# A change to a kernel

A Trainium2 kernel in raw Bass. Each change is traced through the code before it is run; then its result is given, and at the end why.

## The reference

~~~python
import math
import jax
import jax.numpy as jnp
from jax import lax
import numpy as np
D_MODEL = 1024
BATCH = 1
SEQ = 256
DEPTH = 1
D_MIX = D_MODEL
CONV_WIDTH = D_MIX // 2
CONV_GROUPS = 8
CONV_K = 3
GLA_WIDTH = D_MIX - CONV_WIDTH
GLA_HEADS = 4
GLA_DV = GLA_WIDTH // GLA_HEADS
GLA_DK = GLA_DV // 2
GLA_RANK = 16
GLA_NORMALIZER = 16.0
GLA_CHUNK = 64
N_EXPERTS = 32
TOP_K = 4
D_FF = D_MODEL
SWIGLU_LIMIT = 7.0
SWIGLU_ALPHA = 1.702
MOE_BLOCK = 256
RMS_EPS = 1e-5
D_IN = 3 * CONV_WIDTH + 2 * GLA_HEADS * GLA_DK + 2 * GLA_WIDTH + GLA_RANK
kernel_name = "hybrid_conv_gla_moe_block"
def rmsnorm(x, g):
    xf = x.astype(jnp.float32)
    y = xf * lax.rsqrt(jnp.mean(xf * xf, axis=-1, keepdims=True) + RMS_EPS)
    return (y * g.astype(jnp.float32)).astype(x.dtype)
def gla_chunked(q, k, v, log_a):
    bsz, nh, s, dk = q.shape
    dv = v.shape[-1]
    n = s // GLA_CHUNK
    q = q.reshape(bsz, nh, n, GLA_CHUNK, dk)
    k = k.reshape(bsz, nh, n, GLA_CHUNK, dk)
    v = v.reshape(bsz, nh, n, GLA_CHUNK, dv)
    b = jnp.cumsum(log_a.reshape(bsz, nh, n, GLA_CHUNK, dk), axis=3)
    b_last = b[..., -1:, :]
    q_dec = q * jnp.exp(b)
    k_dec = k * jnp.exp(-b)
    mask = jnp.tril(jnp.ones((GLA_CHUNK, GLA_CHUNK), dtype=bool))
    scores = jnp.where(mask, jnp.einsum('bhncd,bhnjd->bhncj', q_dec, k_dec), 0.0)
    o_intra = jnp.einsum('bhncj,bhnjv->bhncv', scores, v)
    kv = jnp.einsum('bhncd,bhncv->bhndv', k * jnp.exp(b_last - b), v)
    decay = jnp.exp(b_last[..., 0, :])
    def step(state, inp):
        dec, kv_n = inp
        return dec[..., None] * state + kv_n, state
    init = jnp.zeros((bsz, nh, dk, dv), q.dtype)
    _, s_before = lax.scan(step, init, (jnp.moveaxis(decay, 2, 0), jnp.moveaxis(kv, 2, 0)))
    s_before = jnp.moveaxis(s_before, 0, 2)
    o_inter = jnp.einsum('bhncd,bhndv->bhncv', q_dec, s_before)
    return (o_intra + o_inter).reshape(bsz, nh, s, dv)
def hybrid_mixer(h, w_in, conv_w, w_gk_up, b_gk_up, gla_norm_g, w_out):
    bsz, s, _ = h.shape
    sizes = [CONV_WIDTH, CONV_WIDTH, CONV_WIDTH, GLA_HEADS * GLA_DK, GLA_HEADS * GLA_DK,
             GLA_WIDTH, GLA_WIDTH, GLA_RANK]
    splits = [int(v) for v in np.cumsum(sizes)[:-1]]
    proj = h @ w_in
    u_h, gate_b, gate_c, q, k, v, g_out, gk_low = jnp.split(proj, splits, axis=-1)
    u = gate_c * u_h
    u_pad = jnp.pad(u, ((0, 0), (CONV_K - 1, 0), (0, 0)))
    conv = conv_w[0] * u_pad[:, 0:s]
    for i in range(1, CONV_K):
        conv = conv + conv_w[i] * u_pad[:, i:i + s]
    y_conv = gate_b * conv
    gk = gk_low @ w_gk_up + b_gk_up
    log_a = jax.nn.log_sigmoid(gk.astype(jnp.float32)) / GLA_NORMALIZER
    def heads(t, d):
        return t.astype(jnp.float32).reshape(bsz, s, GLA_HEADS, d).transpose(0, 2, 1, 3)
    o = gla_chunked(heads(q, GLA_DK) * (GLA_DK ** -0.5), heads(k, GLA_DK),
                    heads(v, GLA_DV), heads(log_a, GLA_DK))
    o = rmsnorm(o, gla_norm_g)
    o = o.transpose(0, 2, 1, 3).reshape(bsz, s, GLA_WIDTH).astype(h.dtype)
    y_gla = o * jax.nn.silu(g_out)
    return jnp.concatenate([y_conv, y_gla], axis=-1) @ w_out
def moe(h, w_router, b_router, w_gate_up, b_gate_up, w_down, b_down):
    bsz, s, d = h.shape
    t = bsz * s
    xf = h.reshape(t, d)
    logits = (xf @ w_router + b_router).astype(jnp.float32)
    top_v, top_i = lax.top_k(logits, TOP_K)
    gates = jax.nn.softmax(top_v, axis=-1).astype(h.dtype)
    tk = t * TOP_K
    e_flat = top_i.reshape(tk).astype(jnp.int32)
    tok_flat = jnp.repeat(jnp.arange(t, dtype=jnp.int32), TOP_K)
    gate_flat = gates.reshape(tk)
    counts = jnp.zeros((N_EXPERTS,), jnp.int32).at[e_flat].add(1)
    padded = ((counts + MOE_BLOCK - 1) // MOE_BLOCK) * MOE_BLOCK
    pad_end = jnp.cumsum(padded)
    pad_start = pad_end - padded
    grp_start = jnp.cumsum(counts) - counts
    order = jnp.argsort(e_flat, stable=True)
    e_sorted = e_flat[order]
    dest = pad_start[e_sorted] + (jnp.arange(tk, dtype=jnp.int32) - grp_start[e_sorted])
    n_rows = (-(-tk // MOE_BLOCK)) * MOE_BLOCK + N_EXPERTS * MOE_BLOCK
    n_blocks = n_rows // MOE_BLOCK
    row_tok = jnp.full((n_rows,), t, jnp.int32).at[dest].set(tok_flat[order])
    row_gate = jnp.zeros((n_rows,), h.dtype).at[dest].set(gate_flat[order])
    block_expert = jnp.minimum(
        jnp.searchsorted(pad_end, jnp.arange(n_blocks, dtype=jnp.int32) * MOE_BLOCK, side='right'),
        N_EXPERTS - 1).astype(jnp.int32)
    x_pad = jnp.concatenate([xf, jnp.zeros((1, d), xf.dtype)], axis=0)
    x_blocks = x_pad[row_tok].reshape(n_blocks, MOE_BLOCK, d)
    def expert_block(args):
        xb, eid = args
        gu = xb @ w_gate_up[eid] + b_gate_up[eid]
        gate = jnp.minimum(gu[:, :D_FF], SWIGLU_LIMIT)
        up = jnp.clip(gu[:, D_FF:], -SWIGLU_LIMIT, SWIGLU_LIMIT)
        glu = gate * jax.nn.sigmoid(gate * SWIGLU_ALPHA)
        return ((up + 1.0) * glu) @ w_down[eid] + b_down[eid]
    out = lax.map(expert_block, (x_blocks, block_expert)).reshape(n_rows, d)
    y = jnp.zeros((t + 1, d), h.dtype).at[row_tok].add(out * row_gate[:, None])[:t]
    return y.reshape(bsz, s, d)
def setup_inputs(seed: int = 0) -> dict:
    key = jax.random.key(seed)
    ks = jax.random.split(key, 17)
    f32 = jnp.float32
    def nrm(k, shape, scale):
        return jax.random.normal(k, shape, f32) * scale
    return {
        "x": nrm(ks[0], (BATCH, SEQ, D_MODEL), 1.0),
        "norm_mix_g": 1.0 + nrm(ks[1], (DEPTH, D_MODEL), 0.02),
        "w_in": nrm(ks[2], (DEPTH, D_MODEL, D_IN), D_MODEL ** -0.5),
        "conv_w": nrm(ks[3], (DEPTH, CONV_K, CONV_WIDTH), CONV_K ** -0.5),
        "w_gk_up": nrm(ks[4], (DEPTH, GLA_RANK, GLA_HEADS * GLA_DK), GLA_RANK ** -0.5),
        "b_gk_up": nrm(ks[5], (DEPTH, GLA_HEADS * GLA_DK), 0.1),
        "gla_norm_g": 1.0 + nrm(ks[6], (DEPTH, GLA_DV), 0.02),
        "w_out": nrm(ks[7], (DEPTH, D_MIX, D_MODEL), D_MIX ** -0.5),
        "norm_ffn_g": 1.0 + nrm(ks[8], (DEPTH, D_MODEL), 0.02),
        "w_router": nrm(ks[9], (DEPTH, D_MODEL, N_EXPERTS), D_MODEL ** -0.5),
        "b_router": nrm(ks[10], (DEPTH, N_EXPERTS), 0.01),
        "w_gate_up": nrm(ks[11], (DEPTH, N_EXPERTS, D_MODEL, 2 * D_FF), D_MODEL ** -0.5),
        "b_gate_up": nrm(ks[12], (DEPTH, N_EXPERTS, 2 * D_FF), 0.02),
        "w_down": nrm(ks[13], (DEPTH, N_EXPERTS, D_FF, D_MODEL), D_FF ** -0.5),
        "b_down": nrm(ks[14], (DEPTH, N_EXPERTS, D_MODEL), 0.02),
        "norm_final_g": 1.0 + nrm(ks[15], (D_MODEL,), 0.02),
    }
def reference(x, norm_mix_g, w_in, conv_w, w_gk_up, b_gk_up, gla_norm_g, w_out,
              norm_ffn_g, w_router, b_router, w_gate_up, b_gate_up, w_down, b_down,
              norm_final_g):
    for l in range(DEPTH):
        h = rmsnorm(x, norm_mix_g[l])
        x = x + hybrid_mixer(h, w_in[l], conv_w[l], w_gk_up[l], b_gk_up[l],
                             gla_norm_g[l], w_out[l])
        h = rmsnorm(x, norm_ffn_g[l])
        x = x + moe(h, w_router[l], b_router[l], w_gate_up[l], b_gate_up[l],
                    w_down[l], b_down[l])
    return rmsnorm(x, norm_final_g)
_drawn_inputs = setup_inputs
def setup_inputs(seed=0):
    import zlib
    import numpy as np
    out = dict(_drawn_inputs(seed))
    spreads = {}
    factors = {'gla_norm_g': 3.248,
     'b_router': 2.917,
     'b_gate_up': 6.225,
     'b_down': 7.204,
     'norm_final_g': 2.868}
    for name, (base, spread) in spreads.items():
        noise = np.random.default_rng([zlib.crc32(name.encode()), seed]).standard_normal(out[name].shape)
        drawn = base * np.exp(spread * noise) if base else spread * noise
        out[name] = jnp.asarray(drawn.astype(out[name].dtype))
    for name, factor in factors.items():
        out[name] = (out[name] * factor).astype(out[name].dtype)
    return out
~~~

## The kernel

This version passes the check below. Parts that the changes do not touch are left out, as marked.

~~~python
import numpy as np
import concourse.bass as bass
from concourse import mybir
from contextlib import ExitStack
P = 128
D = 1024
T = 256
TT = T // P
KT = D // P
CONV = 512
CT = CONV // P
TAPS = 3
# ... lines 13 to 19 left out
QUAD = 32
NORMALIZER = 16.0
E = 32
# ... lines 23 to 27 left out
SLOTS = 64
# ... lines 29 to 33 left out
COL_BGK, COL_GLA, COL_CONV, COL_FFN = 0, 2, 3, 3 + TAPS * CT
NCOLS = COL_FFN + KT
FIRST_KS = ((0, 1), (1, 2), (2, 4), (4, KT))
# ... lines 37 to 43 left out
RING = 12
# ... lines 45 to 53 left out
ITEM_CHUNKS = 6
HALF = 512
FREE = 11
ORDER = (FREE, 2, 3, 4, 5, 6, 7, 8, 9, 0, 1, 10)
IN_PARTS = {10: 2, 11: 2, 12: 4, 13: 4, 14: 2, 15: 2, 16: 2, 17: 2, 18: 2}
QUARTER = 256
EIGHTH = QUARTER // 2
BY_K = CHUNK // KT
HALVES = (0, 4 * BY_K, 8 * BY_K)
QUARTERS = (0, 2 * BY_K, 4 * BY_K, 6 * BY_K, 8 * BY_K)
PIECES = {(E - 1, 2): HALVES, (E - 1, 3): HALVES, (E - 2, 4): HALVES, (E - 2, 5): (0, 2 * BY_K, 4 * BY_K, 8 * BY_K),
          (E - 1, 4): QUARTERS, (E - 1, 5): QUARTERS}
PIECE_BY_PLACE = {(E - 1, 2): 1, (E - 2, 4): 1, (E - 2, 5): 2, (E - 1, 4): 3, (E - 1, 5): 3}
LAST = (E - 1) * ITEM_CHUNKS
SPARE = [ORDER[(LAST + ITEM_CHUNKS + j) % RING] for j in range(RING - ITEM_CHUNKS)]
# ... lines 69 to 82 left out
LOOP_FROM, LOOP_TO = 6, E - 4
MORE_PAIRS = [(LOOP_FROM - 1, 0), (LOOP_FROM - 1, 2), (LOOP_FROM - 1, 4), (LOOP_TO, 0), (LOOP_TO, 2), (LOOP_TO + 1, 0)]
PAIRED = range(LOOP_FROM, LOOP_TO)
FOURS_FROM, FOURS_TO = 14, 22
FOUR = 4
# ... lines 88 to 94 stand in the diff
class InLoop:
    def __init__(self, first, odd):
        self.first, self.odd = first, odd
def number(it):
    return it.first + it.odd if isinstance(it, InLoop) else it
# ... lines 100 to 103 left out
def loads_by_chunk():
    slots = [1, 2, 1, 1, 1, 1, 0, 0, 0, 0, 0, 0]
    made = []
    for g, (it, j) in enumerate(LOAD_ORDER):
        if (it, j) in PIECES:
# ... lines 109 to 126 left out
def build(nc, x, x_cols, cols_in, w_qk, w_in, w_gk_down, w_gk_up, w_out, w_router, b_router, w_expert, w_fours, b_gate_up, w_down_last, b_down, norm_final_g, out):
# ... lines 128 to 133 left out
    ds = bass.ds
# ... lines 135 to 137 left out
    with ctx:
        def sem(name):
            return ctx.enter_context(nc.semaphore(name))
        def at(name, shape, offset, dt=f32):
            return nc.alloc_sbuf_tensor_at(name, shape, dt, offset=LOW + offset)
        def row(names, offset, limit):
            made = []
            for name, shape, dt in names:
                made.append(at(name, shape, offset, dt))
                offset += -(-4 * int(np.prod(shape[1:])) // 32) * 32
            assert offset <= limit, (names[0][0], offset, limit)
            return made
        def slot_at(i):
            return KEPT + ORDER.index(i) * SLOT_BYTES
        def slot_end(i):
            return slot_at(i) + SLOT_BYTES
        ring_four = [at(f"ring{i}", [P, FOUR * CHUNK], KEPT + FOUR * i * SLOT_BYTES) for i in range(RING // FOUR)]
        ring_pair = [ring_four[i // 2][:, i % 2 * 2 * CHUNK:(i % 2 + 1) * 2 * CHUNK] for i in range(RING // 2)]
# ... lines 156 to 171 stand in the diff
             ("rank1", [P, TT, E], f32), ("table", [1, 2 * TABLE], i32),
             ("cols", [P, NCOLS], f32), ("ss", [P, TT], f32),
             ("ss3", [P, 5], f32), ("rest", [P, 4], f32), ("root", [P, TT], f32), ("var", [P, TT], f32), ("lnv", [P, TT], f32), ("rstd", [P, TT], f32), ("tmp2", [P, TT], f32),
# ... lines 175 to 178 left out
        spread_at = 20480 + 1024
        before_at = spread_at + 2048 + 1024
# ... lines 181 to 188 stand in the diff
        h2 = at("h2", [P, TT, KT, P], 16384)
        wr_g, parts_sb, ident4 = row((
            ("wr_g", [P, KT, E], f32), ("parts_sb", [P, P], f32), ("ident4", [P, E], f32)), bias_at, bias_at + 2048)
# ... lines 192 to 227 left out
        assert SLOT_BYTES // 2 + 2048 >= 4 * (GPAD + KT * T)
        g_mix = g_h[:, 0:KT]
        h_t = g_h[:, GPAD:GPAD + KT * T].rearrange("p (k t) -> p k t", k=KT)
# ... lines 231 to 242 stand in the diff
        y2 = [ctx.enter_context(nc.psum_tensor(f"y{t}", [P, 2, HALF], f32)) for t in range(TT)]
        bank += [y2[t][:, n, :] for t in range(TT) for n in range(2)]
        y_ps = [[bank[4 + 2 * t + n] for n in range(2)] for t in range(TT)]
        s_x = [sem(f"x{t}_loaded") for t in range(TT)]
        s_xc = [sem(f"x_columns{i}_loaded") for i in range(len(FIRST_KS))]
# ... lines 248 to 252 left out
        s_bdn = sem("down_biases_loaded")
        s_gfin = sem("g_final_loaded")
        s_slot = [sem(f"slot{i}_loaded") for i in range(RING)]
        s_used = sem("chunk_used")
# ... lines 257 to 313 left out
        s_lg = sem("logits_ready")
# ... lines 315 to 326 left out
        s_gtk = sem("gates_t_ready")
        s_p0 = sem("first_p_row_ready")
        s_p = sem("p_row_ready")
        s_xg = sem("x_gathered")
# ... lines 331 to 334 left out
        s_xr = sem("x_row_ready")
        s_xT = sem("x_turned")
        s_xt = sem("x_t_ready")
        s_pt = sem("p_transposed")
        s_ptk = sem("p_t_ready")
# ... lines 340 to 347 left out
        s_dn = sem("down_ready")
        s_z = sem("z_ready")
        s_y = sem("item_added")
        s_piece = {(it, j): [s_slot[expert_slot(it, j)] if PIECE_BY_PLACE.get((it, j)) == p else sem(f"item{it}_chunk{j}_piece{p}_loaded")
# ... lines 352 to 357 left out
        s_gb = sem("g_final_broadcast")
        s_gbk = sem("g_final_ready")
# ... lines 360 to 406 left out
        def piece_loaded(it, j, p):
            return expert_loaded(it, j) if PIECE_BY_PLACE.get((it, j)) == p else 16
# ... lines 409 to 417 left out
        def _(sp):
# ... lines 419 to 448 left out
            def load_fours():
                with sp.Fori(0, (FOURS_TO - FOURS_FROM) // 2) as two:
                    for i in range(RING // FOUR):
                        chunks = [(InLoop(FOURS_FROM, n // ITEM_CHUNKS), n % ITEM_CHUNKS) for n in range(FOUR * i, FOUR * (i + 1))]
                        sp.wait_ge(s_used, two * RING + (FOURS_FROM * ITEM_CHUNKS + FOUR * (i + 1) - RING))
                        sp.dma_start(ring_four[i][:, :], w_fours[ds(two, 1), i].rearrange("e p n -> p (e n)")).then_inc(
                            s_slot[expert_slot(*chunks[0])], 16)
                        for at, j in chunks[1:]:
                            sp.sem_inc(s_slot[expert_slot(at, j)], 16)
            def load_loop(begin, end):
                with sp.Fori(begin, end, 2) as first:
                    for odd in range(2):
                        for i in range(ITEM_CHUNKS // 2):
                            sp.wait_ge(s_used, first * ITEM_CHUNKS + (odd * ITEM_CHUNKS + 2 * i + 1 - RING + 1))
                            at = InLoop(first, odd)
                            sp.dma_start(ring_pair[odd * ITEM_CHUNKS // 2 + i][:, :],
                                         w_expert[ds(first + odd, 1), i].rearrange("e p n -> p (e n)")).then_inc(
                                             s_slot[expert_slot(at, 2 * i)], 16)
                            sp.sem_inc(s_slot[expert_slot(at, 2 * i + 1)], 16)
            def load_biases():
                sp.wait_ge(s_parts, 1)
# ... lines 470 to 479 stand in the diff
                    load_biases()
                if it in PAIRED:
                    if g == LOOP_FROM * ITEM_CHUNKS:
# ... lines 483 to 486 left out
                if (it, j) in MORE_PAIRS:
                    sp.wait_ge(s_used, g - RING + 2)
                    sp.dma_start(ring_pair[it % 2 * ITEM_CHUNKS // 2 + j // 2][:, :], w_expert[it, j // 2]).then_inc(
                        s_slot[expert_slot(it, j)], 16)
                    sp.sem_inc(s_slot[expert_slot(it, j + 1)], 16)
# ... lines 492 to 627 left out
        def _(act_e):
# ... lines 629 to 752 left out
            for f in range(2):
                act_e.wait_ge((s_xg_a, s_xg)[f], 1)
                act_e.copy(x_row[:, f * 256:(f + 1) * 256], bank[FIRST_ROWS[f]][:, f * 256:(f + 1) * 256]).then_inc((s_xr_a, s_xr)[f], 1)
            act_e.preload_act_table_set("sigmoid_and_others")
            def keep_gathered(it):
                act_e.wait_ge(s_xg, it + 1)
                act_e.copy(x_row[:, :], bank[3][:, :]).then_inc(s_xr, 1)
            def keep_p_t(it):
                act_e.wait_ge(s_pt, it + 1)
                act_e.copy(p_t_of(it)[:, :], bank[3][:, 0:T]).then_inc(s_ptk, 1)
            def keep_gate_up(it, h):
                act_e.wait_ge(s_used, used_after(it, 2 * h + 1))
                act_e.copy(gu_sb[:, h, :], bank[h][:, :]).then_inc(s_guk, 1)
# ... lines 766 to 775 stand in the diff
                if isinstance(it, int) and it == 0:
# ... lines 777 to 791 stand in the diff
                for h in range(2):
                    keep_gate_up(b, h)
# ... lines 794 to 800 stand in the diff
                c = slice(h * QUARTER, (h + 1) * QUARTER)
                act_e.activation(junk, y2[t][:, :, c], ACT.Square,
                                 accum_out=ssh[:, h, t:t + 1]).then_inc(done, 1)
            def last_item():
                act_e.preload_act_table_set("natural_log_exp_and_others")
                act_e.wait_ge(s_dnl, 1)
                act_e.copy(z[:, 0:QUARTER], bank[1][:, 0:QUARTER]).then_inc(s_zl, 1)
                act_e.wait_ge(s_yl, 2)
                squares(0, 0, s_sq, gu_sb[:, 0, :])
                act_e.wait_ge(s_xg2, 1)
# ... lines 811 to 833 stand in the diff
                act_e.wait_ge(s_xgx, 1)
                squares(0, 1, s_sqx, gu_b[:, :, :, :])
                act_e.wait_ge(s_xgx, 2)
            act_e.wait_ge(s_y, 4 * (E - 1) + 2)
            squares(1, 0, s_sq, gu_sb[:, 0, :])
            act_e.wait_ge(s_y, 4 * (E - 1) + 4)
            squares(1, 1, s_sq, x_t[:, :, :])
            def scale(t, c0, c1):
                act_e.activation(y_out[:, t, c0:c1], y_out[:, t, c0:c1], ACT.Copy, scale=rstd[:, t:t + 1]).then_inc(s_fin1, 1)
# ... lines 843 to 849 left out
        def _(dve):
# ... lines 851 to 1172 left out
            dve.tensor_scalar(var[:, 1:2], ss3[:, 4:5], 1.0 / D, rest[:, 2:3], ALU.mult, ALU.add).then_inc(s_tot, 1)
            place_and_rank(0)
            dve.wait_ge(s_lg, 2)
# ... lines 1176 to 1180 left out
            dve.sem_inc(s_lgk, 1)
# ... lines 1182 to 1184 left out
            link(dve.reciprocal(ngt[:, :], ngt[:, :]))
            dve.tensor_tensor(gates[:, :, :], ex[:, :, :],
# ... lines 1187 to 1195 stand in the diff
                    ins = dve.tensor_scalar(p_gate[:, t, :], slots2, rank1[:, t, ds(e, 1)],
# ... lines 1197 to 1207 stand in the diff
                dve.tensor_tensor(x_t[:, :, :].rearrange("p (a f) s -> p a f s", a=2)[:, :, f, :],
                                  bank[(2, 4)[i]][:, 0:256].rearrange("p (f a s) -> p a f s", f=2, a=2),
                                  cols[:, COL_FFN:COL_FFN + KT].rearrange("p (a f s) -> p a f s", a=2, s=1)[:, :, f, :]
                                  .broadcast_to([P, 2, 2, SLOTS]), ALU.mult).then_inc((s_xt_a, s_xt)[i], 1)
            dve.tensor_copy(gates4[:, :, :, :], gates[:, :, :].rearrange("p t (a e) -> p t a e", a=1)
                            .broadcast_to([P, TT, SPLITS, E])).then_inc(s_gtk, 1)
            place_gates(0, slot1[:, :])
            dve.wait_ge(s_gt, 1)
            dve.tensor_copy(gates_t[:, :, :], bank[6][:, 0:T].rearrange("e (t p) -> e t p", t=TT)).then_inc(s_gtk, 1)
# ... lines 1217 to 1239 left out
            def activate_half(it, e, h):
# ... lines 1241 to 1243 left out
                dve.tensor_tensor(gu_b[:, :, :, :],
                                  bank[2][:, :].rearrange("p (f a s) -> p a f s", a=2, f=4),
                                  bias_t[:, :, 4 * h:4 * h + 4, ds(e, 1)]
                                  .broadcast_to([P, 2, 4, SLOTS]), ALU.add).then_inc(s_gur, 1)
# ... lines 1248 to 1252 left out
                dve.scalar_tensor_tensor(out=gu_b[:, 1, :, :], in0=gu_b[:, 1, :, :], scalar=1.0,
                                         in1=gu_b[:, 0, :, :], op0=ALU.add, op1=ALU.mult).then_inc(s_um, 1)
                dve.wait_ge(s_sig, it * 2 + (h + 1))
# ... lines 1256 to 1267 stand in the diff
                    place_extras()
                if isinstance(it, int) and it == FILL_AT:
# ... lines 1270 to 1281 stand in the diff
            def times_g(h, t, done):
                def part(x):
                    return x.rearrange("p (a n) -> p a n", a=2)[:, :, h * QUARTER:(h + 1) * QUARTER]
# ... lines 1285 to 1298 stand in the diff
            times_g(0, 1, s_xg2)
            dve.wait_ge(s_sq, 1)
# ... lines 1301 to 1336 left out
        def _(pe):
            mm = nc.tensor.matmul
# ... lines 1339 to 1360 left out
            def multiply_turned(acc, w, h, first, last):
                for k in range(4):
                    ins = mm(acc.rearrange("p a n -> p (a n)"), h[:, k, :], w[:, k, :], start=first and k == 0, stop=last and k == 3,
                             skip_group_check=True)
# ... lines 1365 to 1612 left out
            mm(bank[5][:, 0:E], before[:, :], chosen[:, 0, :], start=True, stop=True).then_inc(s_rk, 1)
# ... lines 1614 to 1621 left out
            mm(bank[5][:, E:2 * E], before[:, :], chosen[:, 1, :], start=False, stop=True).then_inc(s_rk, 1)
# ... lines 1623 to 1625 left out
            for t in range(TT):
                ins = mm(bank[7][0:E, 256:257], chosen[:, t, :], ones[:, 0:1], start=t == 0, stop=t == TT - 1)
# ... lines 1628 to 1634 stand in the diff
            def turn_first():
                for i in range(2):
                    pe.wait_ge((s_xr_a, s_xr)[i], 1)
                    for f in range(2 * i, 2 * i + 2):
                        ins = nc.tensor.transpose(bank[(2, 4)[i]][:, f % 2 * P:(f % 2 + 1) * P], x_row[:, f * P:(f + 1) * P], ident[:, :])
                    ins.then_inc((s_xT_a, s_xT)[i], 1)
            def turn_gates4():
                pe.wait_ge(s_gtk, 2)
# ... lines 1643 to 1660 left out
            def start_sums():
                pe.wait_ge(s_gtk, 3)
                pe.wait_ge(s_bdn, 16)
                for t in range(TT):
                    for nn in range(2):
                        i = 2 * t + nn
                        mm(y_ps[t][nn][:, :], gates_t[i * E:(i + 1) * E, t, :], bdn[i * E:(i + 1) * E, :],
                           start=False, stop=False, skip_group_check=True, tile_position=(i * E, 0))
# ... lines 1669 to 1672 left out
            def gate_up(it, j, ks):
                h = j // 2
                w = weights(it, j)
                in_pieces = isinstance(it, int) and (it, j) in PIECES
                if 0 in ks and not in_pieces:
                    pe.wait_ge(s_slot[expert_slot(it, j)], expert_loaded(it, j))
                for kk in ks:
                    if in_pieces and kk % 2 == 0:
                        pe.wait_ge(s_piece[it, j][kk // 2], piece_loaded(it, j, kk // 2))
                    k = 4 * (j % 2) + kk
# ... lines 1683 to 1689 stand in the diff
                            ins.then_inc(s_quarter, 1)
                    elif isinstance(it, int) and kk == 1 and (it == 0 or (it, j) == (1, 0)):
# ... lines 1692 to 1721 stand in the diff
                    pe.wait_ge(s_gur, number(it) * 2 + h)
                for f in range(4):
                    ins = nc.tensor.transpose(bank[2][:, f * P:(f + 1) * P], gu_sb[:, h, f * P:(f + 1) * P], ident[:, :])
                ins.then_inc(s_gu, 1)
            def turn_gates(it):
                pe.wait_ge(s_p, number(it) + 1)
                for t in range(TT):
                    ins = nc.tensor.transpose(bank[3][:, t * P:(t + 1) * P], p_gate[:, t, :], ident[:, :])
                ins.then_inc(s_pt, 1)
            def gather_next(it):
# ... lines 1732 to 1751 stand in the diff
                else:
                    pe.wait_ge(s_xt, number(it) + 1)
# ... lines 1754 to 1787 stand in the diff
                             start=True, stop=True)
                ins.then_inc(s_gb, 1)
            def down_half(it, h, ks):
                w = ring[expert_slot(it, 4 + h)][:, :].rearrange("p (k a n) -> p k a n", k=KT, a=2)
                for k in ks:
                    if k * BY_K in PIECES[it, 4 + h]:
                        p = PIECES[it, 4 + h].index(k * BY_K)
                        pe.wait_ge(s_piece[it, 4 + h][p], piece_loaded(it, 4 + h, p))
# ... lines 1796 to 1820 left out
            def products_last_two():
# ... lines 1822 to 1838 stand in the diff
                turn(b, 0)
# ... lines 1840 to 1845 left out
                pe.wait_ge(s_ptk, b + 1)
                down_half(a, 1, range(2))
                pe.wait_ge(s_za, 1)
                scatter_half(a, 0, None)
# ... lines 1850 to 1856 stand in the diff
                down_half(b, 0, range(4, KT)).then_inc(s_dnl, 1)
# ... lines 1858 to 1861 left out
                down_eighth(1, range(KT)).then_inc(s_dn, 1)
                pe.wait_ge(s_sq, 2)
# ... lines 1864 to 1878 stand in the diff
            with pe.If(n > E):
                with pe.Fori(E, n) as it:
                    pe.wait_ge(s_p, it + 1)
# ... lines 1882 to 1888 stand in the diff
    col0 = {UU: 0, BB: CONV, CC: 2 * CONV, QK: 3 * CONV, VV: 4 * CONV, GG: 5 * CONV}
# ... lines 1890 to 1896 left out
    first = [np.concatenate([g_mix, columns[:, 0:FIRST_KS[0][1] * T]], axis=1)]
    laid["x_cols"] = np.concatenate([b.reshape(-1) for b in first + [columns[:, k0 * T:k1 * T] for k0, k1 in FIRST_KS[1:]]])
    down = np.zeros((P, KT, QUAD), w.dtype)
# ... lines 1900 to 1938 left out
~~~

## The check

Each version is built for the chip and then run in the instruction-level simulator with its race detector on. The run must end, and the outputs must be finite and agree with the reference within bounds. A version can fail by a data race, a semaphore race, a deadlock, NaN or inf, wrong values, a read of memory that it has not written, or a refusal by the build. The simulator fills memory that was never written with NaN and refuses most reads of bytes that still belong to an earlier tile. The race detector takes semaphore waits and drains, with what follows from them, as order. Queue order serves between TensorE's matmuls and transposes, except in the row-tile case below; on another engine it does not order a compute instruction's write after an earlier compute instruction's read, whatever the distance. It also counts as data races, when nothing orders them, two engines on one PSUM bank and 32-partition quadrant, reads included; two matmuls from different row tiles of one tiling mode into one bank and quadrant; and two Pool instructions in which different Q7 cores both read or both write the same 16 partitions, the cores being counted from each operand's start partition. A wait on an engine's compute instruction covers its earlier compute instructions. Most reads of SBUF or PSUM bytes last written under another tensor's name are refused, padding included.

## Change 1, to the kernel above

~~~diff
--- before.py
+++ after.py
@@ -88,7 +88,7 @@
 assert LOOP_FROM < FOURS_FROM < FOURS_TO < LOOP_TO and (FOURS_FROM - LOOP_FROM) % 2 == 0 and (FOURS_TO - FOURS_FROM) % 2 == 0
 assert RING % FOUR == 0
 PE_FROM, PE_TO = 2, E - 2
-COUNT_AT, FILL_AT, SPREAD_AT = 4, 5, 12
+COUNT_AT, FILL_AT = 4, 5
 assert LOOP_FROM % 2 == 0 and (LOOP_TO - LOOP_FROM) % 2 == 0 and RING == 2 * ITEM_CHUNKS
 assert PE_FROM <= COUNT_AT and FILL_AT == COUNT_AT + 1 < LOOP_FROM and COUNT_AT % 2 == 0
 assert PE_FROM % 2 == 0 and PE_TO % 2 == 0
@@ -156,16 +156,17 @@
         ring = [ring_pair[ORDER.index(i) // 2][:, ORDER.index(i) % 2 * CHUNK:(ORDER.index(i) % 2 + 1) * CHUNK] for i in range(RING)]
         xs = at("x_sb", [P, TT, D], 0)
         y_t = at("y_t", [P, KT, T], 8192)
-        gu_sb, x_t, p_row, p_gate = row((("gu_sb", [P, 2, HALF], f32), ("x_t", [P, KT, SLOTS], f32),
-                                         ("p_row", [P, TT, SLOTS], f32), ("p_gate", [P, TT, P], f32)), 8192, 16384)
+        gu_sb, x_pair = row((("gu_sb", [P, 2, HALF], f32), ("x_pair", [P, KT, 2, SLOTS], f32)), 8192, 16384)
+        x_t = at("x_t", [P, KT, SLOTS], 12288)
+        bdn = at("bdn", [P, HALF], 14336)
         x_row = at("x_row", [P, HALF], 8192)
         z = at("z", [P, HALF], 8192 + 2048)
         gates4 = at("gates4", [P, TT, SPLITS, E], 8192 + 2048)
         act, gu_b = row((("act", [P, F // P, SLOTS], f32), ("gu_b", [P, 2, 4, SLOTS], f32)), 16384, 20480)
-        (p_t, bdn, gates_t, before, chosen, big_four, spare, hot, bias_t, ident, ones, slot1, gates, rank1, table,
+        (p_t, p_rows, p_gate, gates_t, before, chosen, big_four, spare, hot, bias_t, ident, ones, slot1, gates, rank1, table,
          cols, ss, ss3, rest, root, var, lnv, rstd, tmp2, eps_c, one_c, n_items, cnt, more, block_c, boff_c, exp_c, place, extra1,
          n_f, ngt, ssh, minus_half) = row((
-             ("p_t", [P, T], f32), ("bdn", [P, HALF], f32), ("gates_t", [P, TT, P], f32),
+             ("p_t", [P, T], f32), ("p_rows", [P, TT, 2, SLOTS], f32), ("p_gate", [P, TT, P], f32), ("gates_t", [P, TT, P], f32),
              ("before", [P, P], f32), ("chosen", [P, TT, E], f32), ("big_four", [P, TT, 2 * TOP], f32), ("spare", [P, TT, 8], f32),
              ("hot", [E, BLOCKS - 1, EXTRA], f32), ("bias_t", [P, 2, F // P, E], f32), ("ident", [P, P], f32),
              ("ones", [P, P], f32), ("slot1", [P, P], f32), ("gates", [P, TT, E], f32),
@@ -181,8 +182,7 @@
         bias_at = before_at + 512 + 256 + 2 * 64 + 192
         gates_at = bias_at + 2048 + 3 * 512
         table_at = gates_at + 2 * 256
-        assert spread_at + 4 * D <= bias_at
-        g_bc = at("g_bc", [P, D], spread_at)
+        p_row = p_rows[:, :, 0, :]
         g8 = at("g8", [KT, P], before_at)
         table_f = at("table_f", [1, 2 * TABLE], table_at)
         br_bc = at("br_bc", [P, E], gates_at)
@@ -231,12 +231,22 @@
         y_out = at("y_out", [P, TT, D], slot_at(SPARE[0]))
         slot1x = at("slot1x", [P, BLOCKS, P], slot_at(SPARE[0]) + 12288)
         act_last = at("act_last", [P, F // P, SLOTS], slot_at(SPARE[0]) + 14336)
-        x_t_last = at("x_t_last", [P, KT, SLOTS], slot_at(SPARE[1]))
+        g_bc = at("g_bc", [P, D], slot_at(SPARE[1]) + 4096)
         p_t_last = at("p_t_last", [P, T], slot_at(SPARE[1]) + 2048)
         def act_of(it):
             return act_last if isinstance(it, int) and it == E - 1 else act
-        def x_t_of(it):
-            return x_t_last if isinstance(it, int) and it == E - 1 else x_t
+        def x_columns(it, k):
+            if isinstance(it, InLoop):
+                return x_pair[:, k, it.odd, :]
+            if isinstance(it, int) and it >= PE_TO:
+                return x_pair[:, k, it - PE_TO, :]
+            return x_t[:, k, :]
+        def turned_rows(it):
+            return it + 1 if isinstance(it, int) else it + (1 - PE_TO)
+        def down_done(it, h, extra=False):
+            if isinstance(it, int) and it >= PE_TO:
+                return PE_TO + it + 1
+            return number(it) * 2 + (h - 1 if extra else h + 1)
         def p_t_of(it):
             return p_t_last if isinstance(it, int) and it == E - 1 else p_t
         bank = [ctx.enter_context(nc.psum_tensor(f"bank{i}", [P, 512], f32)) for i in range(4)]
@@ -470,10 +480,10 @@
                 sp.dma_start(early[:, :], w_expert[2, 0][:, CHUNK + 3 * CHUNK // 4:2 * CHUNK]).then_inc(s_early, 16)
                 sp.wait_ge(s_prod, SECOND + PRODUCTS)
                 load(1, 4, 1, slice(0, CHUNK // 4))
-                sp.wait_ge(s_lg, 2)
-                sp.dma_start(bdn[:, :], b_down).then_inc(s_bdn, 16)
                 sp.wait_ge(s_p0, 3)
                 sp.dma_start(bias_t[:, :, :, :], b_gate_up.rearrange("p (a f e) -> p a f e", a=2, f=F // P)).then_inc(s_bias, 16)
+                sp.wait_ge(s_gtk, 1)
+                sp.dma_start(bdn[:, :], b_down).then_inc(s_bdn, 16)
             for g in [0, 1, 2, 6, 7, 3, 4, 5, 8, 9, 10, 11] + list(range(12, len(LOAD_ORDER))):
                 it, j = LOAD_ORDER[g]
                 if g == RING:
@@ -766,10 +776,12 @@
             def sigmoid(it, h):
                 act_e.wait_ge(s_gl, it * 2 + (h + 1))
                 act_e.activation(act_of(it)[:, 4 * h:4 * h + 4, :], gu_b[:, 0, :, :], ACT.Sigmoid, scale=ALPHA).then_inc(s_sig, 1)
-            def keep_z(it):
-                act_e.wait_ge(s_dn, it + 1)
-                act_e.copy(z[:, :], bank[0][:, :]).then_inc(s_z, 1)
-            def evacuate(it, following):
+            def keep_z(it, extra):
+                for h in range(2):
+                    c = slice(h * QUARTER, (h + 1) * QUARTER)
+                    act_e.wait_ge(s_dn, down_done(it, h, extra))
+                    act_e.copy(z[:, c], bank[h][:, 0:QUARTER]).then_inc(s_z, 1)
+            def evacuate(it, extra=False):
                 keep_p_t(it)
                 keep_gate_up(it, 0)
                 sigmoid(it, 0)
@@ -777,15 +789,14 @@
                     act_e.wait_ge(s_gt, 1)
                 keep_gate_up(it, 1)
                 sigmoid(it, 1)
-                if following is not None:
-                    keep_gathered(following)
-                keep_z(it)
+                if isinstance(it, int) and it == 0:
+                    keep_gathered(1)
+                keep_z(it, extra)
             def evacuate_last_two():
                 a, b = E - 2, E - 1
                 keep_p_t(a)
                 keep_gate_up(a, 0)
                 sigmoid(a, 0)
-                keep_gathered(b)
                 keep_gate_up(a, 1)
                 sigmoid(a, 1)
                 keep_p_t(b)
@@ -794,7 +805,7 @@
                     sigmoid(b, h)
                 act_e.wait_ge(s_dna, 1)
                 act_e.copy(z[:, 0:QUARTER], bank[0][:, 0:QUARTER]).then_inc(s_za, 1)
-                act_e.wait_ge(s_dn, a + 1)
+                act_e.wait_ge(s_dn, down_done(a, 0))
                 act_e.copy(z[:, QUARTER:HALF], bank[3][:, 0:QUARTER]).then_inc(s_z, 1)
                 last_item()
             def squares(h, t, done, junk):
@@ -811,23 +822,23 @@
                 squares(0, 1, s_sq, x_t[:, :, :])
                 act_e.wait_ge(s_dna, 2)
                 act_e.copy(z[:, QUARTER:QUARTER + EIGHTH], bank[0][:, 0:EIGHTH]).then_inc(s_za, 1)
-                act_e.wait_ge(s_dn, E)
+                act_e.wait_ge(s_dn, down_done(E - 1, 0))
                 act_e.copy(z[:, QUARTER + EIGHTH:HALF], bank[2][:, 0:EIGHTH]).then_inc(s_z, 1)
             for it in range(LOOP_FROM):
-                evacuate(it, it + 1)
+                evacuate(it)
                 if it == COUNT_AT:
                     act_e.wait_ge(s_pref, 1)
                     act_e.dma_start(g8[:, :], norm_final_g.rearrange("(k p) -> k p", p=P)).then_inc(s_gfin, 16)
             act_e.wait_ge(s_items, 1)
             n = act_e.value_load(n_items[0:1, 0:1], min_val=E, max_val=E + EXTRA)
             with act_e.Fori(LOOP_FROM, E - 2) as it:
-                evacuate(it, it + 1)
+                evacuate(it)
             evacuate_last_two()
             with act_e.If(n > E):
                 act_e.preload_act_table_set("sigmoid_and_others")
                 with act_e.Fori(E, n) as it:
                     keep_gathered(it)
-                    evacuate(it, None)
+                    evacuate(it, True)
                     act_e.wait_ge(s_y, it * 4 + 4)
                 act_e.preload_act_table_set("natural_log_exp_and_others")
                 squares(0, 0, s_sqx, act[:, :, :])
@@ -1187,9 +1198,9 @@
                               ngt[:, :].rearrange("p (t a) -> p t a", a=1).broadcast_to([P, TT, E]), ALU.mult).then_inc(s_gtk, 1)
             dve.wait_ge(s_gtk, 1)
             dve.wait_ge(s_p0, 2 * TT)
-            def place_rows(e, slots):
+            def place_rows(e, slots, odd=0):
                 for t in range(TT):
-                    dve.tensor_scalar(p_row[:, t, :], slots, rank1[:, t, ds(e, 1)], rstd[:, t:t + 1],
+                    dve.tensor_scalar(p_rows[:, t, odd, :], slots, rank1[:, t, ds(e, 1)], rstd[:, t:t + 1],
                                       ALU.is_equal, ALU.mult)
             def place_gates(e, slots2):
                 for t in range(TT):
@@ -1197,11 +1208,18 @@
                                             gates[:, t, ds(e, 1)], ALU.is_equal, ALU.mult)
                 ins.then_inc(s_p, 1)
             def keep_turned(it):
-                dve.wait_ge(s_xT, it + 1)
+                dve.wait_ge(s_xT, turned_rows(it))
                 g = cols[:, COL_FFN:COL_FFN + KT].rearrange("p (a f s) -> p a f s", a=2, s=1)
-                dve.tensor_tensor(x_t_of(it)[:, :, :].rearrange("p (a f) s -> p a f s", a=2),
+                dve.tensor_tensor(x_t[:, :, :].rearrange("p (a f) s -> p a f s", a=2),
                                   bank[3][:, :].rearrange("p (f a s) -> p a f s", f=4, a=2),
                                   g.broadcast_to([P, 2, 4, SLOTS]), ALU.mult).then_inc(s_xt, 1)
+            def keep_pair(it):
+                for h in range(2):
+                    dve.wait_ge(s_xg, it + (2 + h))
+                    dve.tensor_tensor(x_pair[:, 4 * h:4 * h + 4, :, :].rearrange("p k o s -> p k (o s)"),
+                                      bank[3][:, :].rearrange("p (k s) -> p k s", k=4),
+                                      cols[:, COL_FFN + 4 * h:COL_FFN + 4 * h + 4].rearrange("p (k s) -> p k s", s=1)
+                                      .broadcast_to([P, 4, P]), ALU.mult).then_inc(s_xt, 1)
             for i in range(2):
                 dve.wait_ge((s_xT_a, s_xT)[i], 1)
                 f = slice(2 * i, 2 * i + 2)
@@ -1256,12 +1274,15 @@
                 dve.wait_ge(s_um, it * 2 + (h + 1))
                 dve.tensor_tensor(act_of(it)[:, 4 * h:4 * h + 4, :], act_of(it)[:, 4 * h:4 * h + 4, :], gu_b[:, 1, :, :],
                                   ALU.mult).then_inc(s_av, 1)
-            def place_next(it):
+            def place_next(it, odd):
                 dve.wait_ge(s_pt, it + 1)
-                place_rows(it + 1, slot1[:, 0:SLOTS])
+                if isinstance(it, int) and it < PE_FROM:
+                    place_rows(it + 1, slot1[:, 0:SLOTS])
+                if not isinstance(it, int) or 0 < it < PE_TO:
+                    place_rows(it + 2, slot1[:, 0:SLOTS], odd)
                 place_gates(it + 1, slot1[:, :])
-            def activate(it):
-                place_next(it)
+            def activate(it, odd):
+                place_next(it, odd)
                 if isinstance(it, int) and it == 0:
                     dve.wait_ge(s_moved, 2)
                 if isinstance(it, int) and it == COUNT_AT:
@@ -1270,12 +1291,17 @@
                     keep_table()
                 for h in range(2):
                     activate_half(it, it, h)
-                keep_turned(it + 1)
+                if isinstance(it, int) and it == 0:
+                    keep_turned(1)
+                if odd:
+                    keep_pair(it)
             def activate_last_two():
                 a, b = E - 2, E - 1
-                place_next(a)
+                place_next(a, 0)
                 activate_half(a, a, 0)
-                keep_turned(b)
+                for h in range(2):
+                    dve.wait_ge(s_gb, h + 1)
+                    dve.tensor_copy(g_bc[:, h * HALF:(h + 1) * HALF], bank[3][:, :]).then_inc(s_gbk, 1)
                 activate_half(a, a, 1)
                 for h in range(2):
                     activate_half(b, b, h)
@@ -1285,14 +1311,11 @@
                 dve.tensor_tensor(part(y_out[:, t, :]), y2[t][:, :, h * QUARTER:(h + 1) * QUARTER], part(g_bc[:, :]),
                                   ALU.mult).then_inc(done, 1)
             for it in range(LOOP_FROM):
-                activate(it)
+                activate(it, it % 2)
             n = dve.value_load(n_items[0:1, 0:1], min_val=E, max_val=E + EXTRA)
-            with dve.Fori(LOOP_FROM, E - 2) as it:
-                for h in range(2):
-                    with dve.If(it == SPREAD_AT + h):
-                        dve.wait_ge(s_gb, h + 1)
-                        dve.tensor_copy(g_bc[:, h * HALF:(h + 1) * HALF], bank[3][:, :]).then_inc(s_gbk, 1)
-                activate(it)
+            with dve.Fori(LOOP_FROM, PE_TO - 1, 2) as first:
+                for odd in range(2):
+                    activate(first + odd, odd)
             activate_last_two()
             dve.wait_ge(s_gbk, 2)
             dve.wait_ge(s_yl, 4)
@@ -1628,7 +1651,7 @@
             ins.then_inc(s_cnt, 1)
             nb = BLOCKS - 1
             def turn_gathered(it):
-                pe.wait_ge(s_xr, it + 1)
+                pe.wait_ge(s_xr, turned_rows(it))
                 for f in range(4):
                     ins = nc.tensor.transpose(bank[3][:, f * P:(f + 1) * P], x_row[:, f * P:(f + 1) * P], ident[:, :])
                 ins.then_inc(s_xT, 1)
@@ -1683,7 +1706,7 @@
                     if isinstance(it, int) and it == 0 and k == 2:
                         pe.wait_ge(s_xt, 1)
                     for a in range(2):
-                        ins = mm(bank[h][a * SLOTS:(a + 1) * SLOTS, :], x_t_of(it)[:, k, :], w[:, kk, a, :],
+                        ins = mm(bank[h][a * SLOTS:(a + 1) * SLOTS, :], x_columns(it, k), w[:, kk, a, :],
                                  start=k == 0, stop=k == KT - 1)
                     if isinstance(it, int) and it == 0 and j < 2:
                         if kk < 3:
@@ -1692,30 +1715,26 @@
                         ins.then_inc(s_half, 1)
                 if 3 in ks:
                     ins.then_inc(s_used, 1)
-            def column_parts(it):
-                n = 2 if isinstance(it, int) and it == 1 else 1
-                return [slice(i * HALF // n, (i + 1) * HALF // n) for i in range(n)]
-            def down(it, j, ks):
+            def down(it, j, h, ks, extra):
                 w = weights(it, j)
-                in_pieces = isinstance(it, int) and (it, j) in PIECES
-                if 0 in ks and not in_pieces:
+                c = slice(h * QUARTER, (h + 1) * QUARTER)
+                if h == 0 and 0 in ks:
                     pe.wait_ge(s_slot[expert_slot(it, j)], expert_loaded(it, j))
                 for kk in ks:
-                    if in_pieces and kk % 2 == 0:
-                        pe.wait_ge(s_piece[it, j][kk // 2], piece_loaded(it, j, kk // 2))
                     k = 4 * (j - 4) + kk
                     for a in range(2):
-                        for c in column_parts(it) if k in (5, 6) else (slice(0, HALF),):
-                            ins = mm(bank[0][a * SLOTS:(a + 1) * SLOTS, c], act_of(it)[:, k, :], w[:, kk, a, c],
-                                     start=k == 0, stop=k == KT - 1)
-                    if isinstance(it, int) and it == 0 and kk == 1:
+                        ins = mm(bank[h][a * SLOTS:(a + 1) * SLOTS, 0:QUARTER], act_of(it)[:, k, :], w[:, kk, a, c],
+                                 start=k == 0, stop=k == KT - 1)
+                    if isinstance(it, int) and it == 0 and h == 1 and kk == 1:
                         ins.then_inc(s_half, 1)
-                if k == KT - 1:
+                if 3 in ks and j == 5:
                     ins.then_inc(s_dn, 1)
-                    pe.wait_ge(s_dn, number(it) + 1)
-                    pe.sem_inc(s_used, 1)
-                elif 3 in ks:
-                    ins.then_inc(s_used, 1)
+                if 3 in ks and h == 1:
+                    if j == 5:
+                        pe.wait_ge(s_dn, down_done(it, 1, extra))
+                        pe.sem_inc(s_used, 1)
+                    else:
+                        ins.then_inc(s_used, 1)
             def turn(it, h):
                 pe.wait_ge(s_guk, number(it) * 2 + (h + 1))
                 if h == 1 or not isinstance(it, int) or it > 0:
@@ -1732,20 +1751,33 @@
                 pe.wait_ge(s_p, number(it) + 2)
                 pe.wait_ge(s_ptk, number(it) + 1)
                 gather()
-            def scatter(it):
-                pe.wait_ge(s_z, number(it) + 1)
+            def scatter(it, extra):
                 first = isinstance(it, int) and it == 0
                 if first:
                     pe.wait_ge(s_gtk, 3)
                     pe.wait_ge(s_more, 1)
-                for t in range(TT):
-                    for nn in range(2):
-                        r = slice(nn * SLOTS, (nn + 1) * SLOTS)
-                        for c in column_parts(it):
+                for h in range(2):
+                    c = slice(h * QUARTER, (h + 1) * QUARTER)
+                    pe.wait_ge(s_z, down_done(it, h, extra))
+                    for t in range(TT):
+                        for nn in range(2):
+                            r = slice(nn * SLOTS, (nn + 1) * SLOTS)
                             ins = mm(y_ps[t][nn][:, c], p_t_of(it)[r, t * P:(t + 1) * P], z[r, c],
-                                     start=first, stop=False, skip_group_check=True)
-                        ins.then_inc(s_y, 1)
-            def products(it, following):
+                                     start=first and h == 0, stop=False, skip_group_check=True)
+                            if h == 1:
+                                ins.then_inc(s_y, 1)
+            def gather_pair(it, h):
+                if h == 0:
+                    pe.wait_ge(s_p, number(it) + 2)
+                    pe.wait_ge(s_ptk, number(it) + 1)
+                else:
+                    pe.wait_ge(s_xt, number(it) + 2)
+                for k in range(4 * h, 4 * h + 4):
+                    for t in range(TT):
+                        ins = mm(bank[3][:, k % 4 * P:(k % 4 + 1) * P], xs[:, t, k * P:(k + 1) * P],
+                                 p_rows[:, t, :, :].rearrange("p o s -> p (o s)"), start=t == 0, stop=t == TT - 1)
+                ins.then_inc(s_xg, 1)
+            def products(it, extra=False):
                 known = it if isinstance(it, int) else None
                 if known == 0:
                     pe.wait_ge(s_xt_a, 1)
@@ -1754,34 +1786,39 @@
                 gate_up(it, 0, range(4))
                 if known == 0:
                     turn_gates4()
+                if known == 1:
+                    start_sums()
+                if isinstance(it, InLoop) and it.odd == 0:
+                    pe.wait_ge(s_xt, number(it) + 2)
                 turn_gates(it)
                 gate_up(it, 1, range(4))
                 if isinstance(it, InLoop):
                     with pe.If(it.first == COUNT_AT):
                         pe.wait_ge(s_ptk, COUNT_AT + it.odd + 1)
                         (count_extras, fill_table)[it.odd]()
-                        if it.odd == 0:
-                            start_sums()
                         add_rows(it.odd)
-                    with pe.If(it.first == SPREAD_AT):
-                        pe.wait_ge(s_ptk, SPREAD_AT + it.odd + 1)
-                        pe.wait_ge(s_gfin, 16)
-                        broadcast_g(it.odd)
                 gate_up(it, 2, range(0, 2))
                 turn(it, 0)
                 gate_up(it, 2, range(2, 4))
                 gate_up(it, 3, range(4))
                 pe.wait_ge(s_av, number(it) * 2 + 1)
-                down(it, 4, range(0, 2))
+                down(it, 4, 0, range(0, 2), extra)
                 turn(it, 1)
-                down(it, 4, range(2, 4))
-                if following is not None:
+                down(it, 4, 0, range(2, 4), extra)
+                down(it, 4, 1, range(4), extra)
+                next_pair = known == 1 or isinstance(it, InLoop) and it.odd == 1
+                if known == 0:
                     gather_next(it)
+                if next_pair:
+                    gather_pair(it, 0)
                 pe.wait_ge(s_av, number(it) * 2 + 2)
-                down(it, 5, range(4))
-                if following is not None:
-                    turn_gathered(following)
-                scatter(it)
+                for h in range(2):
+                    down(it, 5, h, range(4), extra)
+                if known == 0:
+                    turn_gathered(1)
+                if next_pair:
+                    gather_pair(it, 1)
+                scatter(it, extra)
             def broadcast_g(h):
                 for k in range(4 * h, 4 * h + 4):
                     ins = mm(bank[3][:, k % 4 * P:(k % 4 + 1) * P], ident[0:KT, k:k + 1].broadcast_to([KT, P]), g8[:, :],
@@ -1822,17 +1859,21 @@
                 a, b = E - 2, E - 1
                 pe.wait_ge(s_xt, a + 1)
                 gate_up(a, 0, range(4))
+                pe.wait_ge(s_xt, b + 1)
                 turn_gates(a)
                 gate_up(a, 1, range(4))
                 gate_up(a, 2, range(0, 2))
                 turn(a, 0)
                 gate_up(a, 2, range(2, 4))
-                gather_next(a)
+                pe.wait_ge(s_ptk, a + 1)
+                pe.wait_ge(s_gfin, 16)
+                broadcast_g(0)
                 gate_up(a, 3, range(4))
-                turn_gathered(b)
+                pe.wait_ge(s_gbk, 1)
+                broadcast_g(1)
                 turn(a, 1)
-                pe.wait_ge(s_xt, b + 1)
                 gate_up(b, 0, range(4))
+                pe.wait_ge(s_gbk, 2)
                 turn_gates(b)
                 gate_up(b, 1, range(4))
                 gate_up(b, 2, range(0, 2))
@@ -1850,7 +1891,7 @@
                 down_half(a, 1, range(2, KT)).then_inc(s_dn, 1)
                 pe.wait_ge(s_av, 2 * b + 1)
                 down_half(b, 0, range(0, 2))
-                pe.wait_ge(s_z, b)
+                pe.wait_ge(s_z, down_done(a, 0))
                 scatter_half(a, 1, s_y)
                 down_half(b, 0, range(2, 4))
                 pe.wait_ge(s_av, 2 * b + 2)
@@ -1864,15 +1905,15 @@
                 pe.wait_ge(s_xg2, 2)
                 pe.wait_ge(s_za, 2)
                 scatter_columns(b, slice(QUARTER, QUARTER + EIGHTH), None)
-                pe.wait_ge(s_dn, b + 1)
+                pe.wait_ge(s_dn, down_done(b, 0))
                 pe.sem_inc(s_used, 4)
-                pe.wait_ge(s_z, b + 1)
+                pe.wait_ge(s_z, down_done(b, 0))
                 scatter_columns(b, slice(QUARTER + EIGHTH, HALF), s_y)
             for it in range(PE_FROM):
-                products(it, it + 1)
+                products(it)
             with pe.Fori(PE_FROM, PE_TO, 2) as first:
                 for odd in range(2):
-                    products(InLoop(first, odd), first + (odd + 1))
+                    products(InLoop(first, odd))
             pe.wait_ge(s_items, 1)
             n = pe.value_load(n_items[0:1, 0:1], min_val=E, max_val=E + EXTRA)
             products_last_two()
@@ -1882,7 +1923,7 @@
                     pe.wait_ge(s_ptk, it)
                     gather()
                     turn_gathered(it)
-                    products(it, None)
+                    products(it, True)
 _INS = ["x", "x_cols", "cols", "w_qk", "w_in", "w_gk_down", "w_gk_up", "w_out", "w_router", "b_router", "w_expert", "w_fours", "b_gate_up",
         "w_down_last", "b_down", "norm_final_g"]
 def _lay_out(inputs):
~~~

### Trace

1. Inventory, in diff order.
- `SPREAD_AT` goes.
- `x_pair` is new; `x_t` is at 12288 and `bdn` at 14336. `p_rows` and `p_gate` take `bdn`'s old place in the long row.
- `g_bc` moves to `slot_at(SPARE[1]) + 4096`, and `x_t_last` goes.
- `x_columns`, `turned_rows` and `down_done` are new.
- SP: the `bdn` load moves behind `s_gtk` 1, and the wait on `s_lg` 2 goes.
- ACT: `keep_z` works in two halves from banks 0 and 1. `keep_gathered` stays for item 1 and the extras.
- DVE: `place_rows` takes `odd`, `keep_pair` is new, the loop steps by two, and the `g_bc` copies move to the last pair.
- PE: `down` and `scatter` work by halves, `gather_pair` is new, and `start_sums` moves to item 1. `broadcast_g` moves to item 30.

2. Bytes. `gu_sb` is 8192..12288 and `x_pair` is 8*2*64*4 = 4096, so 12288..16384. `x_t` covers its k 0..3 and `bdn` its k 4..7. In the long row, 2048 for `bdn` becomes 1024 + 1024, so `before_at` = 24576 still holds. `p_rows` is 21504..22528, `p_gate` 22528..23552, `gates_t` 23552..24576.

3. Does `keep_pair(1)` overwrite live `x_t` or `bdn`? It waits `s_xg` 3 and 4, which `gather_pair(1, 0)` and `gather_pair(1, 1)` give. Both follow every `gate_up(1, ...)` and `start_sums()` on PE, so all readers are done. `x_t` is rewritten by `keep_turned` before the extras read it, so its name is right again.

4. The `bdn` DMA lands on `y_t`. `s_gtk` 1 comes from DVE after `dve.wait_ge(s_lg, 2)`, and logits follow the projection that reads `y_t`. The `bias_t` DMA lands on `wr_g`, and the `s_lg` 2 wait before it is gone. `s_p0` 3 remains; with 2*TT counts, the third belongs to tile 1, whose ranks need its logits. The incrementing lines are left out, but this reading keeps the order.

5. `h2` is 8192 bytes at 16384, so tile 1 is 20480..24576 and now lies under `p_rows` and `p_gate`. `p_gate` is written after `s_lg` 2, so it is safe. Is `p_row[:, 0, :]` of item 0 written before PE has read `h2[:, 1]`? `place_and_rank(0)` stands before `dve.wait_ge(s_lg, 2)`, and its body is left out. If it writes `p_row`, safety rests on whether PE reads `h2[:, 1]` before the `s_rk` 1 matmul, and those lines are also left out. This stays open as a possible race.

6. `s_xt` by hand. The first rows give 1, `keep_turned(1)` gives 2, pair 1 gives 3 and 4, pair 3 gives 5 and 6, pair 29 gives 31 and 32. `gather_pair(1, 1)` waits 3. Item 2 waits 3 for k 0..3, then 4 before `turn_gates`, so bank 3 is free and k 4..7 is present. Item 3 waits 4. Item 30 waits 31, then 32. Extra 32 waits 33, given by its own `keep_turned`.

7. `s_xg`: 1, then 2 (`gather_next(0)`), 3, 4, up to 32; extra 32 gives 33 and `keep_gathered` waits 33. `s_xr` and `s_xT` reach 2, and extra 32 waits 32 - 29 = 3. These agree.

8. `p_rows`. At it=1 DVE places item 2 (odd 0) and item 3 (odd 1); at it=2 item 4; at it=28 and 29 items 30 and 31. The write at it=2 waits `s_pt` 3, from `turn_gates(2)`, which follows both halves of `gather_pair(1)`. `gather_pair` waits `s_p` it+2, from `place_gates(it + 1)`, issued after both row placements. Item 30 places none.

9. `gather_pair` arithmetic. xs columns k*128.. by 128 slots (two items) go to a 128-column piece of bank 3. Each group closes before the next start, and the Trainium skill's PSUM page says `first_mm` clears bits and not data, so finished pieces stay. `keep_pair` multiplies four k columns by `COL_FFN + 4h`, which matches k.

10. Bank 3 between `turn_gates(4)` and `turn_gates(5)`: no gather waits `s_ptk` in an even item now. PE waits `s_guk` of item 4 in `turn`, and ACT issues `keep_p_t` before `keep_gate_up`, so that wait covers the read. In odd items `gather_pair` waits `s_ptk`.

11. Down. `down(it, 4, 1, ...)` starts bank 1 while ACT may still read it? `turn(it, 1)` waits `s_guk` it*2+2 first, so no. Bank 0 is guarded by `s_av`. The next item's `gate_up` follows `scatter`'s two `s_z` waits. `s_dn`: items 0..29 give 60, item 30 gives 61 (30+30+1), item 31 62, extra 32 gives 63 and 64 (64-1, 64). `s_used` still gets one each for j=4 and j=5, and `s_half` still two.

12. `z` halves: columns 256..511 are written while PE reads 0..255, which is disjoint. `scatter(0)` starts only with h=0; h=1 columns find clear bits and overwrite.

13. `start_sums` now follows `scatter(0)` and `gate_up(1, 0)`. No wait of PE proves `scatter(0)` complete, whereas formerly `s_ptk` did. Bank y[0][1] takes rows 64..127 from `scatter` and rows 32..63 from `start_sums`. These are row tiles of 64 and of 32, so not of one tiling mode, and full-height matmuls of `gate_up` stand between. The collision as checked needs one mode. Some risk remains.

14. `g_bc` lies in the slot of chunk (30, 1) if slots follow `ORDER`. `broadcast_g(0)` is issued after `gate_up(a, 1)`, and DVE writes after `s_gb` 1. `p_t_last` ends at +3072, below +4096. PE waits `s_gbk` 1 before the second broadcast and 2 before `turn_gates(b)`. DVE reaches the copies after half 0 of item 30, whose inputs PE issued earlier; no cycle.

15. The DVE loop runs 6, 8, ..., 28, covering items 6..29. `down` lost its pieces, which concern only items 30 and 31, served by `down_half` and `down_eighth`.

16. Weighing. Every printed count agrees. The candidates are the first `p_row` against `h2` (step 5), then `start_sums` against `scatter(0)` (step 13), both as race B and neither shown by printed lines. The riskiest new access is `keep_pair` over `x_t` and `bdn`, closed by `dve.wait_ge(s_xg, it + (2 + h))`. The forecast is a pass, with moderate doubt.

Verdict before the run: it passes the check (chance of passing: 64 in 100).

### Result

The version passed the check. It also gave the right result on a Trainium2 chip.

## Why change 1 passed

A near version gave wrong values:

~~~text
output 0 (1, 256, 1024): relative error 2.345e-02 (under 2e-2 is asked for); farthest at (0, 213, 571): 8.974461555480957 for 6.872894287109375
~~~

From that version to this one:

~~~diff
--- before.py
+++ after.py
@@ -1764,5 +1764,5 @@
                             r = slice(nn * SLOTS, (nn + 1) * SLOTS)
                             ins = mm(y_ps[t][nn][:, c], p_t_of(it)[r, t * P:(t + 1) * P], z[r, c],
-                                     start=first, stop=False, skip_group_check=True)
+                                     start=first and h == 0, stop=False, skip_group_check=True)
                             if h == 1:
                                 ins.then_inc(s_y, 1)
~~~

The easiest place to break is item 0's scatter, now made in two column halves into the same banks. It is kept right by `start=first and h == 0, stop=False, skip_group_check=True`. By the Trainium skill's PSUM page, a starting matmul clears the written-bits of its whole 2 KiB bank in the quadrants written. It leaves the data alone. A later matmul without start overwrites where the bit is clear.

With `start=first` in both halves, the second half of item 0 clears the bits of columns 0 to 255 after the first half has stored its sums. `start_sums`, now called in item 1 with `start=False`, is the next write there. It covers all 512 columns, so it replaces item 0's contribution in columns 0 to 255 of all four banks.

The message fits: the values are finite, and the farthest output column, 571, is column 59 of the second bank of its token tile. In the passing version the second half needs no start: its own columns already have clear bits from the first half's start, so it overwrites them and leaves the first half's bits set.

The trace in hindsight. Step 12 decided it: "`scatter(0)` starts only with h=0; h=1 columns find clear bits and overwrite." It did not follow the loss to `start_sums`, and step 16 ranked `keep_pair` as riskiest instead.

Step 10 is false in "no gather waits `s_ptk` in an even item now": `gather_next(0)` still waits `s_ptk` 1, and the extra item 32 waits `s_ptk` 32 before `gather()`. Its closure for item 4 stands.

Step 5 rested on left-out lines, and step 4 in part. The pass shows no race was reported for `p_row` against `h2`, or for `start_sums` against `scatter(0)` in step 13. The correct chip result does not prove every timing safe there.

To carry over. When a matmul that opens an accumulation is split by columns within one PSUM bank, check that only the first part issued there has start set, and find the next accumulating write to the other columns.
